# A change to a kernel

A Trainium2 kernel in raw Bass. Each change is traced through the code before it is run; then its result is given, and at the end why.

## The inputs

From the reference program:

~~~python
D_MODEL = 1024
BATCH = 1
SEQ = 1024
DEPTH = 1
CHUNK = 64
Q_BLOCK = 128
EPS = 1e-6
CONV_CH = D_MODEL
CONV_WIDTH = 31
MLA_HEADS = 8
QK_NOPE = 128
QK_ROPE = 64
V_DIM = 128
Q_LORA = D_MODEL // 4
KV_LORA = D_MODEL // 4
ROPE_THETA = 10000.0
PEER_HEADS = 8
PEER_KEYS = 128
PEER_EXPERTS = PEER_KEYS * PEER_KEYS
PEER_QDIM = 256
PEER_TOPK = 16
TOKEN_BLOCK = 128
IN_SIZES = (CONV_CH, CONV_CH, Q_LORA, KV_LORA, QK_ROPE, D_MODEL, D_MODEL)
IN_COLS = sum(IN_SIZES)
IN_SPLITS = [int(i) for i in np.cumsum(IN_SIZES)[:-1]]
kernel_name = "hybrid_conformer_mla_peer_block"
_drawn_inputs = setup_inputs
def setup_inputs(seed: int = 0) -> dict:
    key = jax.random.key(seed)
    ks = jax.random.split(key, 24)
    def nrm(k, shape, scale):
        return jax.random.normal(k, shape, dtype=jnp.float32) * scale
    def gain(k, shape):
        return 1.0 + nrm(k, shape, 0.02)
    L = DEPTH
    return {
        "x": nrm(ks[0], (BATCH, SEQ, D_MODEL), 1.0),
        "norm_mix_g": gain(ks[1], (L, D_MODEL)),
        "w_in": nrm(ks[2], (L, D_MODEL, IN_COLS), D_MODEL ** -0.5),
        "b_gate": nrm(ks[3], (L, 2, D_MODEL), 0.02),
        "conv_dw": nrm(ks[4], (L, CONV_WIDTH, CONV_CH), CONV_WIDTH ** -0.5),
        "conv_dw_b": nrm(ks[5], (L, CONV_CH), 0.02),
        "conv_ln_g": gain(ks[6], (L, CONV_CH)),
        "conv_ln_b": nrm(ks[7], (L, CONV_CH), 0.02),
        "conv_w_pw": nrm(ks[8], (L, CONV_CH, D_MODEL), CONV_CH ** -0.5),
        "q_norm_g": gain(ks[9], (L, Q_LORA)),
        "w_q_up": nrm(ks[10], (L, Q_LORA, MLA_HEADS * (QK_NOPE + QK_ROPE)), Q_LORA ** -0.5),
        "kv_norm_g": gain(ks[11], (L, KV_LORA)),
        "w_kv_up": nrm(ks[12], (L, KV_LORA, MLA_HEADS * (QK_NOPE + V_DIM)), KV_LORA ** -0.5),
        "mla_w_o": nrm(ks[13], (L, MLA_HEADS * V_DIM, D_MODEL), (MLA_HEADS * V_DIM) ** -0.5),
        "w_out": nrm(ks[14], (L, D_MODEL, D_MODEL), D_MODEL ** -0.5),
        "norm_ffn_g": gain(ks[15], (L, D_MODEL)),
        "peer_w_q": nrm(ks[16], (L, D_MODEL, PEER_HEADS * PEER_QDIM), D_MODEL ** -0.5),
        "peer_sub_keys": nrm(ks[17], (L, PEER_HEADS, 2, PEER_KEYS, PEER_QDIM // 2), (PEER_QDIM // 2) ** -0.5),
        "peer_u": nrm(ks[18], (L, PEER_EXPERTS, D_MODEL), D_MODEL ** -0.5),
        "peer_v": nrm(ks[19], (L, PEER_EXPERTS, D_MODEL), D_MODEL ** -0.5),
        "norm_final_g": gain(ks[20], (D_MODEL,)),
    }
def setup_inputs(seed=0):
    import zlib
    import numpy as np
    out = dict(_drawn_inputs(seed))
    spreads = {}
    factors = {'norm_mix_g': 6.937,
     'b_gate': 8.0,
     'conv_dw_b': 4.627,
     'conv_ln_g': 7.296,
     'conv_ln_b': 8.0,
     'q_norm_g': 8.0,
     'kv_norm_g': 8.0,
     'norm_ffn_g': 8.0,
     'peer_w_q': 3.954,
     'peer_sub_keys': 3.959,
     'peer_u': 4.358,
     'peer_v': 3.944,
     'norm_final_g': 2.951}
    for name, (base, spread) in spreads.items():
        noise = np.random.default_rng([zlib.crc32(name.encode()), seed]).standard_normal(out[name].shape)
        drawn = base * np.exp(spread * noise) if base else spread * noise
        out[name] = __import__('jax').numpy.asarray(drawn.astype(out[name].dtype))
    for name, factor in factors.items():
        out[name] = (out[name] * factor).astype(out[name].dtype)
    return out
~~~

## The kernel

This version passes the check below. Parts that the changes do not touch are left out, as marked.

~~~python
import math
import numpy as np
P = 128
D = 1024
T = 1024
KC = D // P
HALF = 512
TAPS = 31
HEADS = 8
NOPE, ROPE, VDIM = 128, 64, 128
LORA = 256
LC = LORA // P
# ... lines 13 to 22 left out
W_GATE = W_GLU + 16
W_MLAOUT = W_GATE + 16
W_CONVOUT = W_MLAOUT + 8
W_OUT = W_CONVOUT + 8
W_ROUTER = W_OUT + 8
# ... lines 28 to 32 left out
J_GATE = J_GLU + 16
J_LN_MEAN = J_GATE + 16
J_MLAOUT = J_LN_MEAN + 1
J_LN_VAR = J_MLAOUT + 4
J_CONVOUT = J_LN_VAR + 5
J_OUT = J_CONVOUT + 8
J_NORM_H = J_OUT + 8
# ... lines 40 to 46 stand in the diff
G_BLOCKS = T // G_BATCH
# ... lines 48 to 56 stand in the diff
J_NORM_OUT = J_EXP + (GROUPS - GROUPS_AHEAD) * STEP_JOBS
V_GMIX, V_BM, V_BC, V_DWB, V_LNG, V_LNB, V_QG, V_KG, V_GFFN, V_GFIN = 0, 8, 16, 24, 32, 40, 48, 50, 52, 60
V_DW = 68
V_COLS = V_DW + KC * TAPS
def build(nc, xT, wproj, whead, keysT, uT, vtab, vecs, tables, rotary, outT):
# ... lines 62 to 65 left out
    mm = nc.tensor.matmul
    base = (nc.sbuf_base + 31) // 32 * 32
    def at(name, shape, kib, dt=f32):
        return nc.alloc_sbuf_tensor_at(name, shape, dt, offset=base + int(kib * 1024))
# ... lines 70 to 73 left out
    PAD = TAPS - 1
    conv = at("conv", [P, KC, PAD + T], 64)
# ... lines 76 to 82 left out
    turned = at("turned", [ROPE, 2, HALF], 169)
    q_rope = at("q_rope", [ROPE, 2, T], 173)
    v_head = at("v_head", [P, 2, QT, VDIM], 189)
    hw_q = at("hw_q", [P, LC, 2 * P], 197.5)
    hw_kv = at("hw_kv", [P, LC, 2 * P], 199.5)
    w1_hi = at("w1_hi", [P, 2, KC, P], 113, f32r)
    w1_lo = at("w1_lo", [P, 2, KC, P], 121, f32r)
    w2_hi = at("w2_hi", [P, 2, KC, P], 145, f32r)
    w2_lo = at("w2_lo", [P, 2, KC, P], 153, f32r)
    wring = at("wring", [P, 4, KC, P], 129)
# ... lines 93 to 98 stand in the diff
    conv_sum = at("conv_sum", [P, 2, T], 189)
    tabs = at("tabs", [P, 3, P], 201.5)
    vec = at("vec", [P, V_COLS], 203)
    negmax = at("negmax", [P, 2], 204.5)
    expsum = at("expsum", [P, 2], 204.625)
    spare = at("spare", [P, 32], 204.75)
    ones, ident, iota = tabs[:, 0, :], tabs[:, 1, :], tabs[:, 2, :]
# ... lines 106 to 140 left out
    g_raw = at("g_raw", [P, 2, G_BLOCKS, GROUP * G_BATCH], 177)
# ... lines 142 to 145 left out
    ahead_hi = at("ahead_hi", [P, 2, KC, P], 8, f32r)
    ahead_lo = at("ahead_lo", [P, 2, KC, P], 16, f32r)
    ahead_out = at("ahead_out", [P, 2, T], 24)
    g_dram = nc.dram_tensor("g_dram", [G_BLOCKS, P, P * G_BATCH], f32).ap()
    h_dram = nc.dram_tensor("h_dram", [P, KC, T], f32).ap()
    gate_dram = nc.dram_tensor("gate_dram", [16, P, T], f32).ap()
    ahead_dram = nc.dram_tensor("ahead_dram", [AHEAD, P, T], f32).ap()
    ps = nc.alloc_psum_tensor("ps", [P, 4, T], f32)
# ... lines 154 to 160 stand in the diff
        centred=1, ln_ready=1, silu_ready=1, y_hi_ready=1, y_split=1, merged_ready=1, m_hi_ready=1, m_split=1, h_ready=1,
        xn_ready=1, xhi_ready=1, xlo_ready=1, wq_hi_ready=1, wq_split=1,
        shifted_ready=1, weight_exp=1, sel_ready=1, selT_ready=1, hot_ready=1,
        a_ready=1, a_hi_ready=1, a_split=1, u_hi_ready=1, u_split=1, v_hi_ready=1, v_split=1,
        final_ready=1, dve_step=1)
    S = {}
    for name, n in names.items():
        made = [nc.alloc_semaphore(f"{name}{k}" if n > 1 else name) for k in range(n)]
        S[name] = made if n > 1 else made[0]
    job_done, slot_free = S["job_done"], S["slot_free"]
    def wait_job(eng, j):
        eng.wait_ge(job_done, j + 1)
    def wait_slot(eng, j, rounds=0):
        eng.wait_ge(slot_free[j % 4], rounds + j // 4)
# ... lines 175 to 178 left out
    def w_split_place(w):
        hi, lo = (w1_hi, w1_lo) if w < W_MLAOUT else (w2_hi, w2_lo)
# ... lines 181 to 184 left out
    def _(sp):
# ... lines 186 to 198 left out
        with sp.Fori(0, 5) as i:
# ... lines 200 to 203 left out
        def gate_store(k, i=0, more=True):
            wait_read(sp, J_GATE + k, i)
            sp.dma_start(gate_dram[i * 4 + k], gate[:, k % 2]).then_inc(S["gate_out"][k % 2], 16)
            if more:
                next_w(W_GATE + k + 6, i)
        with sp.Fori(0, 3) as i:
            for k in range(4):
                gate_store(k, i)
        for k in range(12, 16):
# ... lines 213 to 226 stand in the diff
                sp.wait_ge(S["gate_used"], i * 4 + m - 1)
                load_gate(m, i)
        for m in range(4):
            branch_loads(m)
        with sp.Fori(0, 3) as i:
            for m in range(4, 8):
                branch_loads(m, i)
        next_w(W_OUT + 4)
        next_w(W_OUT + 5)
        wait_job(sp, J_OUT - 1)
        for k in range(4):
            sp.dma_start(act[:, 2 * k:2 * k + 2, :], xT[:, 2 * k:2 * k + 2, :]).then_inc(S["x_again"][k], 16)
        for w in range(W_OUT + 6, W_OUT + 12):
            next_w(w)
        wait_job(sp, J_NORM_H - 1)
# ... lines 242 to 247 left out
        def tile_ahead(n, j, i=0, step=0, jstep=0, more=True, between=None):
            if more:
                sp.wait_ge(S["u_split"], i * step + (n + 1))
                load_ahead(n + 2, i, step)
            if between:
                between()
            wait_read(sp, j, i * (jstep // 4))
            sp.dma_start(ahead_dram[i * step + n], ahead_out[:, n % 2]).then_inc(S["ahead_out"][n % 2], 16)
        load_ahead(0)
        load_ahead(1)
        def router_loads(i, h, more_w=True):
# ... lines 259 to 262 left out
            for m in range(4):
                tile_ahead(4 * h + m, J_ROUTER + R_JOBS * h + R_HIDDEN[m], i, 8, 2 * R_JOBS)
        with sp.Fori(0, 3) as i:
            router_loads(i, 0)
# ... lines 267 to 286 stand in the diff
            sp.dma_start(v_raw[:, k], vtab[e]).then_inc(S["v_in"][k], 16)
        def load_g(g, k):
            cols = g_dram.rearrange("b p (g c) -> g p b c", c=GROUP * G_BATCH)
            sp.dma_start(g_raw[:, k], cols[g]).then_inc(S["g_in"][k], 16)
        def ahead_loads(s, k, first=False):
            for n in range(GROUP):
                if not first:
# ... lines 294 to 297 left out
            load_g(s * 2 + k, k)
            for n in range(GROUP):
                if not first:
# ... lines 301 to 306 stand in the diff
            ahead_loads(s, 0)
            ahead_loads(s, 1)
        def expert_loads(s, k, more_u=True, more_g=True):
# ... lines 310 to 315 left out
            if more_u:
                for n in range(GROUP):
                    sp.wait_ge(S["u_split"], s * 4 + 2 * k + 3 + n)
                    load_u(s * 4 + (2 * k + 4 + n), n)
        load_u(AHEAD, 0)
        load_u(AHEAD + 1, 1)
        sp.wait_ge(S["a_ready"], AHEAD - GROUP)
        load_g(GROUPS_AHEAD, 0)
        for n in range(GROUP):
            sp.wait_ge(S["u_split"], AHEAD + n + 1)
            load_u(AHEAD + 2 + n, n)
        with sp.Fori(GROUPS_AHEAD // 2, GROUPS // 2 - 1) as s:
# ... lines 328 to 336 left out
    def _(pe):
        used = {"sq": 0}
        def three_passes(out, hi, lo, m_hi, m_lo, first, last_one):
            mm(out, hi, m_hi, start=first, stop=False)
            mm(out, hi, m_lo, start=False, stop=False)
            return mm(out, lo, m_hi, start=False, stop=last_one)
        def project(j, w, in_hi, in_lo, i=0, by_chunk=None):
# ... lines 344 to 346 left out
            for half in range(2):
                cols = slice(half * HALF, (half + 1) * HALF)
                for c in range(KC):
                    if by_chunk and half == 0:
                        pe.wait_ge(by_chunk, c + 1)
                    last = three_passes(ps[:, j % 4, cols], hi[:, c, :], lo[:, c, :], in_hi[:, c, cols],
                                        in_lo[:, c, cols], c == 0, c == KC - 1)
            last.then_inc(job_done, 1)
# ... lines 355 to 377 stand in the diff
            j, w = J_LATENT + k, W_LATENT + k
            if j >= 4:
                wait_slot(pe, j)
            pe.wait_ge(S["w_split"], w + 1)
            hi, lo = w_split_place(w)
            for half in range(2):
                cols = slice(half * HALF, (half + 1) * HALF)
                for c in range(KC):
                    if k == 0 and half == 0:
                        pe.wait_ge(S["xlo_ready"], c + 1)
                    last = three_passes(ps[:, j % 4, cols], hi[:, c, :], lo[:, c, :], in_hi[:, c, cols],
                                        in_lo[:, c, cols], c == 0, c == KC - 1)
            last.then_inc(job_done, 1)
        ones_sum(J_NORM_Q, square_tiles(LC))
        ones_sum(J_NORM_KV, square_tiles(LC))
        with pe.Fori(0, 8) as i:
            for k in range(4):
                project(J_GLU + k, W_GLU + k, in_hi, in_lo, i)
        unit_bank, out_bank = ps[:, 3, 0:HALF], ps[:, 3, HALF:T]
        def unit(s, par, u, wait_free=True):
# ... lines 398 to 403 left out
            half = u % 2
            if u < 6:
                w, first, tile = ((hw_q, P, 0), (hw_q, 0, 0), (hw_kv, 0, 2))[u // 2]
                for c in range(LC):
                    last = mm(unit_bank, w[:, c, first:first + P], latent[:, tile + c, half * HALF:(half + 1) * HALF],
                              start=c == 0, stop=c == LC - 1)
            else:
                for t in range(QT // 2):
                    tok = slice(half * HALF + t * P, half * HALF + (t + 1) * P)
                    for c in range(LC):
                        last = mm(unit_bank[:, t * P:(t + 1) * P], latent[:, 2 + c, tok], hw_kv[:, c, P:2 * P],
                                  start=c == 0, stop=c == LC - 1)
            last.then_inc(S["unit_done"], 1)
        def scores(s, par, i):
# ... lines 418 to 420 left out
            rows = slice(i * P, (i + 1) * P)
            width = (i + 1) * P
            for c0 in range(0, width, HALF):
                cols = slice(c0, min(width, c0 + HALF))
                mm(ps[:, i % 2, cols], q_nope[:, par, rows], k_nope[:, par, cols], start=True, stop=False)
                last = mm(ps[:, i % 2, cols], q_rope[:, par, rows], k_rope[:, cols], start=False, stop=True)
            last.then_inc(S["s_ready"], 1)
        def attention_step(s, par, i, has_next=True):
# ... lines 429 to 431 left out
            for b in range(i + 1):
                last = nc.tensor.transpose(ps[:, 2, b * P:(b + 1) * P], probs[:, i % 2, b * P:(b + 1) * P], ident)
# ... lines 434 to 446 left out
            for b in range(i + 1):
                last = mm(out_bank[:, (i % 4) * P:(i % 4 + 1) * P], v_head[:, par, b, :], probsT[:, i % 2, b, :],
# ... lines 449 to 452 left out
        for j in range(J_LN_MEAN - 4, J_LN_MEAN):
# ... lines 454 to 458 left out
        with pe.Fori(0, HEADS // 2 - 1) as s:
            for par in range(2):
                for i in range(QT):
                    attention_step(s, par, i)
# ... lines 463 to 473 stand in the diff
            for k in range(4):
                project(J_CONVOUT + k, W_CONVOUT + k, in_hi, in_lo, i, S["y_split"] if k == 0 else None)
# ... lines 476 to 482 stand in the diff
                last = three_passes(ps[:, j % 4, cols], hi[:, c, :], lo[:, c, :],
                                    x_hi[:, c, cols], x_lo[:, c, cols], c == 0, c == KC - 1)
            return last
        pe.wait_ge(S["xlo_ready"], 2 * KC)
        pe.wait_ge(S["keys_in"], 16)
        with pe.Fori(0, HEADS) as h:
            def queries(k):
                j = J_ROUTER + R_QUERY + k
                wait_slot(pe, j, h * 2)
                pe.wait_ge(S["wq_split"], h * 2 + k + 1)
                for half in range(2):
                    last = hidden_half(j, wq_hi[:, k], wq_lo[:, k], half)
                last.then_inc(job_done, 1)
            def key_scores(k):
                j = J_ROUTER + R_SCORE + k
                wait_slot(pe, j, h * 2)
                wait_read(pe, J_ROUTER + R_QUERY + k, h * 2)
                for t in range(QT):
                    last = mm(ps[:, j % 4, t * P:(t + 1) * P], query[:, k, t * P:(t + 1) * P],
                              keys[:, bass.ds(h * 2 + k, 1), :].rearrange("p a k -> p (a k)"), start=True, stop=True)
                last.then_inc(job_done, 1)
            def hidden_ahead(m):
                j = J_ROUTER + R_HIDDEN[m]
                wait_slot(pe, j, h * 2)
                pe.wait_ge(S["u_split"], h * 4 + m + 1)
                for half in range(2):
                    last = hidden_half(j, ahead_hi[:, m % 2], ahead_lo[:, m % 2], half)
                last.then_inc(job_done, 1)
            queries(0)
            queries(1)
            hidden_ahead(0)
            key_scores(0)
            key_scores(1)
# ... lines 516 to 521 stand in the diff
            wait_slot(pe, j)
            for t in range(QT):
                last = nc.tensor.transpose(ps[:, j % 4, t * P:(t + 1) * P], sel[:, n, t, :], ident)
            last.then_inc(job_done, 1)
        with pe.Fori(0, G_BLOCKS // 2) as i:
            for q in range(4):
                def g_job(r):
                    j = J_G + 5 * q + r
                    wait_slot(pe, j, i * (G_JOBS // 4))
                    pe.wait_ge(S["hot_ready"], i * 16 + (4 * q + r + 1))
                    for t in range(G_TOK):
                        last = mm(ps[:, j % 4, t * P:(t + 1) * P], hot2[:, r % 2, t, :], hot1[:, r % 2, t, :],
                                  start=True, stop=True)
                    last.then_inc(job_done, 1)
                j = J_G + 5 * q + 4
# ... lines 537 to 547 stand in the diff
            hidden_half(j, u_hi[:, e], u_lo[:, e], 1).then_inc(job_done, 1)
        def value_job(j, rounds, hi, lo, place, c):
            wait_slot(pe, j, rounds)
            for half in range(2):
                cols = slice(half * HALF, (half + 1) * HALF)
                for n in range(GROUP):
                    feats = slice(c * P, (c + 1) * P)
                    last = three_passes(ps[:, j % 4, cols], hi[:, n, feats], lo[:, n, feats],
                                        a_hi[:, place, n, cols], a_lo[:, place, n, cols], n == 0, n == GROUP - 1)
            last.then_inc(job_done, 1)
        def expert_step(s, k, has_next=True):
            j = J_STEP + STEP_JOBS * k
            if has_next:
                for n in range(GROUP):
                    pe.wait_ge(S["u_split"], s * 4 + 2 * k + 3 + n)
# ... lines 563 to 568 left out
        with pe.Fori(0, GROUPS_AHEAD // 2) as s:
            for k, (hi, lo) in enumerate(((v_hi, v_lo), (v_hi_odd, v_lo_odd))):
                pe.wait_ge(S["v_split"], s * 4 + 2 * k + 2)
                pe.wait_ge(S["a_split"], s * 4 + 2 * k + 2)
                for c in range(KC):
                    value_job(J_AHEAD + KC * k + c, s * 4, hi, lo, k, c)
        for n in range(GROUP):
            pe.wait_ge(S["u_split"], AHEAD + n + 1)
            hidden_job(J_EXP + n, 0, n)
        with pe.Fori(GROUPS_AHEAD // 2, GROUPS // 2 - 1) as s:
            expert_step(s, 0)
# ... lines 580 to 586 stand in the diff
        count = {"sq": 0, "rstd": 0}
        def square(tile):
            n = count["sq"]
            count["sq"] += 1
            if n >= 2:
                sc.wait_ge(S["sq_used"], n - 1)
            fn(squares[:, n % 2, :], tile, ACT.Square).then_inc(S["sq_ready"], 1)
        def root():
            count["rstd"] += 1
            sc.wait_ge(S["var_ready"], count["rstd"])
            fn(rstd[:], rstd[:], ACT.Sqrt).then_inc(S["rstd_ready"], 1)
        def w_hi_copy(w, i=0):
            sc.wait_ge(S["w_in"][w % 4], i * 16 + (w // 4 + 1) * 16)
            fn(flat(w_split_place(w)[0]), flat(wring[:, w % 4]), ACT.Copy).then_inc(S["w_hi_ready"], 1)
        def normed_hi(hi, first):
            for c in range(KC):
                sc.wait_ge(S["xn_ready"], first + c + 1)
                fn(hi[:, c, :], gate[:, c % 2, :], ACT.Copy).then_inc(S["xhi_ready"], 1)
# ... lines 605 to 608 left out
        w_hi_copy(0)
        w_hi_copy(1)
# ... lines 611 to 613 left out
        for k in range(5):
            j = J_LATENT + k
            wait_job(sc, j)
            w_hi_copy(k + 2)
            if k < 4:
                square(ps[:, j % 4, :])
                fn(latent[:, k, :], ps[:, j % 4, :], ACT.Copy).then_inc(slot_free[j % 4], 1)
        root()
        root()
        with sc.Fori(0, 4) as i:
            for n in range(2):
# ... lines 625 to 627 left out
                fn(gate[:, n, :], ps[:, j % 4, :], ACT.Sigmoid).then_inc(slot_free[j % 4], 1)
                w_hi_copy(W_GLU + 2 * n + 2, i)
                wait_job(sc, i * 4 + (j + 1))
                fn(conv[:, bass.ds(i * 2 + n, 1), PAD:].rearrange("p a t -> p (a t)"), ps[:, (j + 1) % 4, :],
                   ACT.Copy).then_inc(slot_free[(j + 1) % 4], 1)
                w_hi_copy(W_GLU + 2 * n + 3, i)
        def gate_job(k, i=0, more=True):
            wait_job(sc, i * 4 + (J_GATE + k))
            if k >= 2:
                sc.wait_ge(S["gate_out"][k % 2], i * 32 + 16 * (k // 2))
            else:
                sc.wait_ge(S["u_ready"], 2 + KC - 1 + k)
            fn(gate[:, k % 2, :], ps[:, (J_GATE + k) % 4, :], ACT.Sigmoid,
               bias=vec[:, bass.ds(i * 4 + (V_BM + k), 1)]).then_inc(slot_free[(J_GATE + k) % 4], 1)
            if more:
                w_hi_copy(W_GATE + k + 2, i)
        for k in range(4):
            gate_job(k)
        with sc.Fori(0, 2) as i:
            for k in range(4, 8):
                gate_job(k, i)
        for k in range(12, 16):
            gate_job(k, more=k < 14)
        def unit_copy(s, par, u):
# ... lines 652 to 654 left out
            half = slice((u % 2) * HALF, (u % 2 + 1) * HALF)
            out = (q_nope[:, par, half], k_nope[:, par, half],
                   v_head[:, par, (u % 2) * 4:(u % 2 + 1) * 4, :].rearrange("p t v -> p (t v)"))[u // 2 - 1]
            fn(out, ps[:, 3, 0:HALF], ACT.Copy, scale=SCALE if u < 4 else 1.0).then_inc(S["unit_read"], 1)
        def exps(s, par, i):
# ... lines 660 to 664 left out
            fn(probs[:, i % 2, 0:width], ps[:, i % 2, 0:width], ACT.Exp, bias=negmax[:, i % 2:i % 2 + 1],
               accum_out=expsum[:, i % 2:i % 2 + 1]).then_inc(S["exp_ready"], 1)
        def copy_out(s, par, part):
            sc.wait_ge(S["pv_done"], s * 16 + (par * 8 + 4 * part + 4))
            cols = slice(part * HALF, (part + 1) * HALF)
            fn(in_hi[:, bass.ds(s * 2 + par, 1), cols].rearrange("p a t -> p (a t)"), ps[:, 3, HALF:T],
               ACT.Copy).then_inc(S["o_copied"], 1)
        def attention_step(s, par, i, has_next=True, first=False):
# ... lines 673 to 680 left out
            if i == 0 and not first:
# ... lines 682 to 684 left out
            fn(probsT[:, i % 2, 0:i + 1, :].rearrange("p b k -> p (b k)"), ps[:, 2, 0:width],
# ... lines 686 to 688 left out
        sc.nop().then_inc(S["pt_copied"], 1)
        for u in range(8):
            if u == 6:
                sc.wait_ge(S["conv_ready"], KC)
            unit_copy(0, 0, u)
        exps(0, 0, 0)
        for par in range(2):
            for i in range(QT):
                attention_step(0, par, i, first=par + i == 0)
        with sc.Fori(1, HEADS // 2 - 1) as s:
            for par in range(2):
                for i in range(QT):
                    attention_step(s, par, i)
        for par in range(2):
            for i in range(QT):
                attention_step(HEADS // 2 - 1, par, i, has_next=par == 0)
# ... lines 705 to 722 stand in the diff
            w_hi_copy(W_MLAOUT + c + 2)
        for c in range(KC):
            sc.wait_ge(S["ln_ready"], c + 1)
            fn(conv[:, c, PAD:], conv[:, c, PAD:], ACT.Silu, scale=vec[:, V_LNG + c:V_LNG + c + 1],
               bias=vec[:, V_LNB + c:V_LNB + c + 1]).then_inc(S["silu_ready"], 1)
        wait_job(sc, J_MLAOUT + 7)
        w_hi_copy(W_CONVOUT)
        wait_job(sc, J_MLAOUT + 8)
        sc.wait_ge(S["silu_ready"], KC)
        for c in range(KC):
            fn(in_hi[:, c, :], conv[:, c, PAD:], ACT.Copy).then_inc(S["y_hi_ready"], 1)
            if c == 0:
                w_hi_copy(W_CONVOUT + 1)
        for c in range(KC):
            wait_job(sc, J_CONVOUT + c)
# ... lines 738 to 747 stand in the diff
        normed_hi(x_hi, KC)
        def split_wq(n, i=0):
            w = W_ROUTER + n
            sc.wait_ge(S["w_in"][w % 4], i * 16 + (w // 4 + 1) * 16)
            fn(flat(wq_hi[:, n % 2]), flat(wring[:, w % 4]), ACT.Copy).then_inc(S["wq_hi_ready"], 1)
        def ahead_hi_copy(e, i=0, step=0):
            sc.wait_ge(S["u_in"][e % 2], i * (8 * step) + (e // 2 + 1) * 16)
            fn(flat(ahead_hi[:, e % 2]), flat(ahead_raw[:, e % 2]), ACT.Copy).then_inc(S["u_hi_ready"], 1)
        def ahead_gelu(e, j, i=0, step=0, jstep=0, more=True):
            wait_job(sc, i * jstep + j)
            if e >= 2 or not isinstance(i, int):
                sc.wait_ge(S["ahead_out"][e % 2], i * (8 * step) + e // 2 * 16)
            fn(ahead_out[:, e % 2, :], ps[:, j % 4, :], ACT.Gelu_apprx_tanh).then_inc(slot_free[j % 4], 1)
            if more:
                ahead_hi_copy(e + 2, i, step)
        def router_head(i, h, more_w=True):
            for k in range(2):
                j = J_ROUTER + R_JOBS * h + R_QUERY + k
                wait_job(sc, i * (2 * R_JOBS) + j)
                fn(query[:, k, :], ps[:, j % 4, :], ACT.Copy).then_inc(slot_free[j % 4], 1)
                if more_w:
                    split_wq(2 * h + k + 2, i)
            for m in range(4):
                ahead_gelu(4 * h + m, J_ROUTER + R_JOBS * h + R_HIDDEN[m], i, 8, 2 * R_JOBS)
# ... lines 772 to 778 left out
        router_head(0, 1)
        with sc.Fori(1, 3) as i:
            router_head(i, 0)
# ... lines 782 to 792 stand in the diff
                    sc.wait_ge(S["g_out"][b], i * 16)
                for r in range(4):
                    j = J_G + 5 * q + r
                    wait_job(sc, i * G_JOBS + j)
# ... lines 797 to 807 stand in the diff
        def gelu(j, s, e):
            wait_job(sc, s * 20 + j)
            sc.wait_ge(S["a_split"], s * 4 + e - 1)
            fn(hidden[:, e % 2, :], ps[:, j % 4, :], ACT.Gelu_apprx_tanh).then_inc(slot_free[j % 4], 1)
        def a_hi_copy(s, e, place):
            sc.wait_ge(S["a_ready"], s * 4 + e + 1)
            fn(a_hi[:, place, e % 2, :], hidden[:, e % 2, :], ACT.Copy).then_inc(S["a_hi_ready"], 1)
        def v_hi_copy(s, e, place=v_hi):
            sc.wait_ge(S["v_in"][e % 2], s * 32 + (e // 2 + 1) * 16)
            fn(place[:, e % 2, :], v_raw[:, e % 2, :], ACT.Copy).then_inc(S["v_hi_ready"], 1)
        def ahead_group(s, k):
            for n in range(GROUP):
# ... lines 820 to 826 stand in the diff
                wait_job(sc, s * (2 * KC) + (J_AHEAD + KC * k - KC - 1))
                ahead_group(s, k)
        def expert_step(s, k, has_next=True, more_u=True):
            wait_job(sc, s * 20 + (J_STEP + STEP_JOBS * k - 1))
            for n in range(GROUP):
                v_hi_copy(s, 2 * k + n)
            if has_next:
# ... lines 834 to 838 left out
                for n in range(GROUP):
                    a_hi_copy(s, 2 * k + 2 + n, (k + 1) % 2)
        wait_job(sc, J_EXP - 1)
        u_hi_copy(AHEAD, 0)
        u_hi_copy(AHEAD + 1, 1)
        for n in range(GROUP):
            gelu(J_EXP + n, 0, AHEAD + n)
            u_hi_copy(AHEAD + 2 + n, n)
        for n in range(GROUP):
            a_hi_copy(0, AHEAD + n, 0)
        with sc.Fori(GROUPS_AHEAD // 2, GROUPS // 2 - 1) as s:
# ... lines 850 to 853 left out
        for c in range(KC):
            wait_read(sc, J_NORM_OUT - KC + c)
# ... lines 856 to 858 left out
    def _(pool):
# ... lines 860 to 863 left out
        def ahead_lo_sub(e, i=0, step=0):
            pool.wait_ge(S["u_hi_ready"], i * step + e + 1)
            nc.gpsimd.tensor_tensor(flat(ahead_lo[:, e % 2]), flat(ahead_raw[:, e % 2]), flat(ahead_hi[:, e % 2]),
                                    ALU.subtract).then_inc(S["u_split"], 1)
        def router_head(i, h, more_w=True):
# ... lines 869 to 871 left out
            for m in range(4):
                ahead_lo_sub(4 * h + m + 2, i, 8)
        def w_lo_sub(w, i=0, step=4):
            pool.wait_ge(S["w_hi_ready"], i * step + (w + 1))
            hi, lo = w_split_place(w)
            nc.gpsimd.tensor_tensor(flat(lo), flat(wring[:, w % 4]), flat(hi), ALU.subtract).then_inc(S["w_split"], 1)
        for w in range(W_GLU + 2):
            w_lo_sub(w)
        with pool.Fori(0, 4) as i:
            for n in range(2):
                w_lo_sub(W_GLU + 2 * n + 2, i)
                j = J_GLU + 2 * n
                wait_read(pool, j, i)
                wait_read(pool, j + 1, i)
                out = conv[:, bass.ds(i * 2 + n, 1), PAD:].rearrange("p a t -> p (a t)")
                nc.gpsimd.tensor_tensor(out, out, gate[:, n, :], ALU.mult).then_inc(S["u_ready"], 1)
# ... lines 888 to 896 stand in the diff
        ahead_lo_sub(1)
        with pool.Fori(0, 3) as i:
            router_head(i, 0)
# ... lines 900 to 908 stand in the diff
        step = S["dve_step"]
        chain = {"base": 0, "n": 0}
        def link(ins, back=0):
# ... lines 912 to 922 left out
        def rstd_of(j, width):
            wait_job(v, j)
            dv.tensor_scalar(rstd[:], ps[:, j % 4, :], 1.0 / width, EPS, ALU.mult, ALU.add).then_inc(slot_free[j % 4], 1)
            wait_read(v, j)
            dv.reciprocal(rstd[:], rstd[:]).then_inc(S["var_ready"], 1)
            count["norm"] += 1
            v.wait_ge(S["rstd_ready"], count["norm"])
        v.wait_ge(S["consts_in"], 48)
        def normed_split(src, gain, lo, hi, first):
            for c in range(KC):
                if c >= 2:
                    v.wait_ge(S["xlo_ready"], first + c - 1)
                dv.scalar_tensor_tensor(gate[:, c % 2, :], src[:, c, :], vec[:, gain + c:gain + c + 1], rstd[:],
                                        ALU.mult, ALU.mult).then_inc(S["xn_ready"], 1)
                if c >= 1:
                    lo_sub(lo, hi, first, c - 1)
            lo_sub(lo, hi, first, KC - 1)
            v.wait_ge(S["xlo_ready"], first + KC)
        def lo_sub(lo, hi, first, c):
            v.wait_ge(S["xhi_ready"], first + c + 1)
            v.wait_ge(S["xn_ready"], first + c + 1)
            dv.tensor_tensor(lo[:, c, :], gate[:, c % 2, :], hi[:, c, :], ALU.subtract).then_inc(S["xlo_ready"], 1)
# ... lines 945 to 948 left out
        v.nop().then_inc(S["u_ready"], 2)
        link(dv.memset(conv[:, :, 0:PAD], 0.0))
        j = J_LATENT + 4
        wait_job(v, j)
        dv.tensor_tensor(conv_sum[0:ROPE, 0, :], ps[0:ROPE, j % 4, :], rot[0:ROPE, :], ALU.mult)
        dv.tensor_tensor(conv_sum[0:ROPE, 1, :], ps[ROPE:P, j % 4, :], rot[ROPE:P, :],
                         ALU.mult).then_inc(slot_free[j % 4], 1)
        wait_read(v, j)
        dv.tensor_tensor(k_rope[:], conv_sum[0:ROPE, 0, :], conv_sum[0:ROPE, 1, :],
                         ALU.add).then_inc(S["krope_ready"], 1)
        for lat, (j, g) in enumerate(((J_NORM_Q, V_QG), (J_NORM_KV, V_KG))):
            rstd_of(j, LORA)
            for c in range(LC):
# ... lines 962 to 964 left out
        with v.Fori(0, 4) as i:
            end = enter_loop(i, 2 * TAPS)
            v.wait_ge(S["u_ready"], i * 2 + 4)
            def tile(n, k):
                return conv[:, bass.ds(i * 2 + n, 1), k:k + T].rearrange("p a t -> p (a t)")
            def tap(n, k):
                return vec[:, bass.ds(i * (2 * TAPS) + (V_DW + n * TAPS + k), 1)]
            for k in range(TAPS):
                for n in range(2):
                    if k == 0:
                        ins = dv.tensor_scalar(conv_sum[:, n, :], tile(n, 0), tap(n, 0),
                                               vec[:, bass.ds(i * 2 + (V_DWB + n), 1)], ALU.mult, ALU.add)
                    else:
                        out = tile(n, PAD) if k == PAD else conv_sum[:, n, :]
                        ins = dv.scalar_tensor_tensor(out, tile(n, k), tap(n, k), conv_sum[:, n, :],
                                                      ALU.mult, ALU.add)
                    link(ins, back=1)
            v.wait_ge(step, chain["base"] + chain["n"])
            v.nop().then_inc(S["conv_ready"], 2)
        leave_loop(end, 2 * TAPS, 4)
        def turn(s, par, u):
            v.wait_ge(S["unit_done"], s * 16 + (par * 8 + u + 1))
            half = slice(u * HALF, (u + 1) * HALF)
            for n in range(2):
                part = slice(n * ROPE, (n + 1) * ROPE)
                ins = dv.scalar_tensor_tensor(turned[:, n, :], ps[part, 3, 0:HALF], SCALE, rot[part, half],
                                              ALU.mult, ALU.mult)
            link(ins)
            v.nop().then_inc(S["unit_read"], 1)
            dv.tensor_tensor(q_rope[:, par, half], turned[:, 0, :], turned[:, 1, :],
                             ALU.add).then_inc(S["q_rope_ready"], 1)
            v.wait_ge(S["q_rope_ready"], s * 4 + (par * 2 + u + 1))
        def row_max(s, par, i):
            width = (i + 1) * P
            v.wait_ge(S["s_ready"], s * 16 + (par * 8 + i + 1))
            link(dv.memset(ps[0:CHUNK, i % 2, width - CHUNK:width], -1e30))
            dv.tensor_reduce(negmax[:, i % 2:i % 2 + 1], ps[:, i % 2, 0:width], AX.X, ALU.max,
                             negate=True).then_inc(S["max_ready"], 1)
        def split_out(s, par, part):
            v.wait_ge(S["o_copied"], s * 4 + (par * 2 + part + 1))
            cols = slice(part * HALF, (part + 1) * HALF)
            out = [x[:, bass.ds(s * 2 + par, 1), cols].rearrange("p a t -> p (a t)") for x in (in_lo, in_hi)]
            dv.tensor_tensor(out[0], ps[:, 3, HALF:T], out[1], ALU.subtract).then_inc(S["o_split"], 1)
# ... lines 1008 to 1024 left out
        v.nop().then_inc(S["o_split"], 1)
# ... lines 1026 to 1044 left out
        def mla_branch(c):
# ... lines 1046 to 1051 left out
            v.nop().then_inc(S["gate_used"], 1)
        wait_job(v, J_LN_MEAN)
        dv.tensor_scalar(rstd[:], ps[:, J_LN_MEAN % 4, :], 1.0 / D, None,
                         ALU.mult).then_inc(slot_free[J_LN_MEAN % 4], 1)
        wait_read(v, J_LN_MEAN)
        for c in range(KC):
            dv.tensor_tensor(conv[:, c, PAD:], conv[:, c, PAD:], rstd[:], ALU.subtract).then_inc(S["centred"], 1)
# ... lines 1059 to 1061 left out
        for c in range(KC):
            dv.tensor_tensor(conv[:, c, PAD:], conv[:, c, PAD:], rstd[:], ALU.mult).then_inc(S["ln_ready"], 1)
        for c in range(4, KC):
            mla_branch(c)
        for c in range(KC):
            v.wait_ge(S["y_hi_ready"], c + 1)
            dv.tensor_tensor(in_lo[:, c, :], conv[:, c, PAD:], in_hi[:, c, :], ALU.subtract).then_inc(S["y_split"], 1)
        v.wait_ge(S["y_split"], KC)
        for c in range(KC):
# ... lines 1071 to 1076 left out
            dv.tensor_tensor(merged[:, c, :], merged[:, c, :], gate[:, c % 2, :],
                             ALU.add).then_inc(S["merged_ready"], 1)
            v.wait_ge(S["merged_ready"], c + 1)
            v.nop().then_inc(S["gate_used"], 1)
            v.wait_ge(S["m_hi_ready"], c + 1)
            dv.tensor_tensor(m_lo[:, c, :], merged[:, c, :], m_hi[:, c, :], ALU.subtract).then_inc(S["m_split"], 1)
        for c in range(KC):
# ... lines 1084 to 1086 left out
            dv.tensor_tensor(act[:, c, :], ps[:, j % 4, :], act[:, c, :], ALU.add).then_inc(slot_free[j % 4], 1)
            wait_read(v, j)
            v.nop().then_inc(S["h_ready"], 1)
# ... lines 1090 to 1100 left out
        with v.Fori(0, HEADS) as h:
            end = enter_loop(h, 25)
            for k in range(2):
                j = J_ROUTER + R_SCORE + k
                wait_job(v, h * R_JOBS + j)
# ... lines 1106 to 1116 left out
                v.nop().then_inc(slot_free[j % 4], 1)
# ... lines 1118 to 1165 left out
        for n in range(3):
            wait_read(v, J_SEL + n)
        with v.Fori(0, G_BLOCKS // 2) as i:
            for q in range(4):
                for r in range(4):
                    wait_job(v, i * G_JOBS + (J_G + 5 * q + r - (2 if r >= 2 else 3)))
# ... lines 1172 to 1177 left out
        def u_lo_sub(s, e):
            v.wait_ge(S["u_hi_ready"], s * 4 + e + 1)
            k = e % 2
            dv.tensor_tensor(flat(u_lo[:, k]), flat(u_raw[:, k]), flat(u_hi[:, k]), ALU.subtract).then_inc(S["u_split"], 1)
# ... lines 1182 to 1212 left out
        def accumulate(s, j, rounds, before):
            for c in range(KC):
# ... lines 1215 to 1217 left out
                dv.tensor_tensor(act[:, c, :], ps[:, (j + c) % 4, :], act[:, c, :],
                                 ALU.add).then_inc(slot_free[(j + c) % 4], 1)
        def ahead_group(s, k):
            for n in range(GROUP):
                v_lo_sub(s, 2 * k + n, v_hi_odd if k else v_hi, v_lo_odd if k else v_lo)
            for n in range(GROUP):
                weigh(None, s, 2 * k + n)
            for n in range(GROUP):
                a_lo_sub(s, 2 * k + n, k)
# ... lines 1227 to 1255 left out
def kernel(**inputs):
# ... lines 1257 to 1265 left out
    at = 2 * D
# ... lines 1267 to 1289 left out
    def cols(x):
# ... lines 1291 to 1309 left out
~~~

## The check

Each version is built for the chip and then run in the instruction-level simulator with its race detector on. The run must end, and the outputs must be finite and agree with the reference within bounds. A version can fail by a data race, a semaphore race, a deadlock, NaN or inf, wrong values, a read of memory that it has not written, or a refusal by the build. The simulator fills memory that was never written with NaN and refuses most reads of bytes that still belong to an earlier tile.

## Change 1, to the kernel above

~~~diff
--- before.py
+++ after.py
@@ -40,7 +40,8 @@
 J_ROUTER = J_NORM_H + 1
 R_JOBS = 8
 R_QUERY, R_SCORE, R_HIDDEN = 0, 3, (2, 5, 6, 7)
-J_SEL = J_ROUTER + 8 * R_JOBS
+ROUTER_AHEAD = 34
+J_SEL = J_ROUTER + 8 * R_JOBS + 2
 J_G = J_SEL + 3
 G_TOK = 8
 G_BATCH = 64
@@ -48,9 +49,10 @@
 G_JOBS = 20
 GROUP = 2
 GROUPS = EXPERT_TILES // GROUP
-AHEAD = 64
+AHEAD = ROUTER_AHEAD + 2 * G_BLOCKS + 2
 GROUPS_AHEAD = AHEAD // GROUP
-J_AHEAD = J_G + G_BLOCKS // 2 * G_JOBS
+J_BEHIND_G = J_G + G_BLOCKS // 2 * G_JOBS
+J_AHEAD = J_BEHIND_G + 2
 STEP_JOBS = GROUP + KC
 J_EXP = J_AHEAD + GROUPS_AHEAD * KC
 J_STEP = J_EXP + GROUP - STEP_JOBS * GROUPS_AHEAD
@@ -93,6 +95,7 @@
     latent = at("latent", [P, 4, T], 145)
     k_rope = at("k_rope", [ROPE, T], 161)
     rot = at("rot", [P, T], 165)
+    total = at("total", [P, T], 161)
     rstd = at("rstd", [P, T], 169)
     squares = at("squares", [P, 2, T], 173)
     gate = at("gate", [P, 2, T], 181)
@@ -154,7 +157,7 @@
     names = dict(
         consts_in=1, x_in=4, x_again=4, w_in=4, hw_q_in=1, hw_kv_in=1, unit_done=1, unit_read=1, q_rope_ready=1, keys_in=1, u_in=2, v_in=2, g_in=2, g_out=2, y_out=1, h_out=1, h_in=1, ahead_out=2, hid_in=2,
         job_done=1, slot_free=4,
-        sq_ready=1, sq_used=1, var_ready=1, rstd_ready=1,
+        sq_ready=1, sq_used=1, add_done=1, var_ready=1, rstd_ready=1,
         lat_normed=1, krope_ready=1,
         w_hi_ready=1, w_split=1, gate_out=2, gate_in=2, gate_used=1, u_ready=1, conv_ready=1,
         s_ready=1, max_ready=1, exp_ready=1, p_ready=1, pt_ready=1, pt_copied=1, pv_done=1, o_copied=1, o_split=1,
@@ -213,14 +216,15 @@
             gate_store(k, more=k < 14)
         def load_gate(n, i=0):
             sp.dma_start(gate[:, n % 2], gate_dram[i * 4 + n]).then_inc(S["gate_in"][n % 2], 16)
-        for k in range(2):
-            sp.wait_ge(S["gate_out"][k], 16 * 8)
-            load_gate(k)
+        sp.wait_ge(S["gate_out"][0], 16 * 8)
+        load_gate(0)
         with sp.Fori(1, HEADS) as h:
             sp.wait_ge(S["unit_done"], h * 8 - 4)
             sp.dma_start(flat(hw_q[:]), whead[h, 0]).then_inc(S["hw_q_in"], 16)
             sp.wait_ge(S["unit_done"], h * 8)
             sp.dma_start(flat(hw_kv[:]), whead[h, 1]).then_inc(S["hw_kv_in"], 16)
+        wait_job(sp, J_LN_MEAN)
+        load_gate(1)
         def branch_loads(m, i=0):
             next_w(W_MLAOUT + 4 + m, i)
             if m >= 2:
@@ -267,20 +271,20 @@
             router_loads(i, 1)
         router_loads(3, 0, more_w=False)
         router_loads(3, 1, more_w=False)
-        def g_loads(i, last=False):
+        for m in range(2):
+            tile_ahead(ROUTER_AHEAD - 2 + m, J_SEL - 2 + m)
+        def g_loads(i):
             for q in range(4):
                 def g_store():
                     wait_read(sp, J_G + 5 * q + 3, i * (G_JOBS // 4))
                     sp.dma_start(g_dram[i * 2 + q // 2],
                                  gblock[:, q // 2].rearrange("p a t -> p (a t)")).then_inc(S["g_out"][q // 2], 16)
-                tile_ahead(AHEAD // 2 + q, J_G + 5 * q + 4, i, 4, G_JOBS, more=not (last and q >= 2),
-                           between=g_store if q % 2 else None)
-        with sp.Fori(0, G_BLOCKS // 2 - 1) as i:
+                tile_ahead(ROUTER_AHEAD + q, J_G + 5 * q + 4, i, 4, G_JOBS, between=g_store if q % 2 else None)
+        with sp.Fori(0, G_BLOCKS // 2) as i:
             g_loads(i)
-        g_loads(G_BLOCKS // 2 - 1, last=True)
         for k in range(2):
             sp.wait_ge(S["g_out"][k], 16 * G_BLOCKS // 2)
-            sp.wait_ge(S["ahead_out"][k], 16 * AHEAD // 2)
+            sp.wait_ge(S["ahead_out"][k], 16 * (AHEAD // 2 - 1))
         def load_u(e, k):
             sp.dma_start(flat(u_raw[:, k]), uT[e]).then_inc(S["u_in"][k], 16)
         def load_v(e, k):
@@ -301,6 +305,10 @@
                     sp.wait_ge(S["a_split"], s * 4 + 2 * k - 1 + n)
                 sp.dma_start(hidden[:, n], ahead_dram[s * 4 + (2 * k + n)]).then_inc(S["hid_in"][n], 16)
         ahead_loads(0, 0, first=True)
+        for m in range(2):
+            tile_ahead(AHEAD - 2 + m, J_BEHIND_G + m, more=False)
+        for k in range(2):
+            sp.wait_ge(S["ahead_out"][k], 16 * AHEAD // 2)
         sp.dma_start(act[:], h_dram).then_inc(S["h_in"], 16)
         ahead_loads(0, 1)
         with sp.Fori(1, GROUPS_AHEAD // 2) as s:
@@ -355,23 +363,26 @@
         def ones_sum(j, tiles):
             if j >= 4:
                 wait_slot(pe, j)
-            for n, (sem, value, tile, after) in enumerate(tiles):
-                pe.wait_ge(sem, value)
+            for n, (ready, tile) in enumerate(tiles):
+                pe.wait_ge(S["sq_ready"], ready)
                 for half in range(2):
                     cols = slice(half * HALF, (half + 1) * HALF)
                     last = mm(ps[:, j % 4, cols], ones, tile[:, cols], start=n == 0, stop=n == len(tiles) - 1,
                               skip_group_check=True)
-                if after is not None:
-                    last.then_inc(after, 1)
-            if tiles[-1][3] is None:
-                last.then_inc(job_done, 1)
-            else:
-                pe.wait_ge(tiles[-1][3], used["sq"])
-                pe.nop().then_inc(job_done, 1)
+                last.then_inc(S["sq_used"], 1)
+            pe.wait_ge(S["sq_used"], used["sq"])
+            pe.nop().then_inc(job_done, 1)
+        def total_sum(j, adds, tile):
+            wait_slot(pe, j)
+            pe.wait_ge(S["add_done"], adds)
+            for half in range(2):
+                cols = slice(half * HALF, (half + 1) * HALF)
+                last = mm(ps[:, j % 4, cols], ones, tile[:, cols], start=True, stop=True)
+            last.then_inc(job_done, 1)
         def square_tiles(n):
             first = used["sq"]
             used["sq"] += n
-            return [(S["sq_ready"], k + 1, squares[:, k % 2, :], S["sq_used"]) for k in range(first, first + n)]
+            return [(k + 1, squares[:, k % 2, :]) for k in range(first, first + n)]
         pe.wait_ge(S["consts_in"], 48)
         ones_sum(J_NORM_X, square_tiles(KC))
         for k in range(5):
@@ -463,11 +474,11 @@
         for par in range(2):
             for i in range(QT):
                 attention_step(HEADS // 2 - 1, par, i, has_next=par == 0)
-        ones_sum(J_LN_MEAN, [(S["conv_ready"], KC, conv[:, c, PAD:], None) for c in range(KC)])
+        total_sum(J_LN_MEAN, KC - 1, gate[:, 1, :])
         pe.wait_ge(S["o_split"], 2 * HEADS + 1)
         for c in range(4):
             project(J_MLAOUT + c, W_MLAOUT + c, in_hi, in_lo)
-        ones_sum(J_LN_VAR, square_tiles(KC))
+        total_sum(J_LN_VAR, 2 * KC - 1, total)
         for c in range(4, KC):
             project(J_MLAOUT + c + 1, W_MLAOUT + c, in_hi, in_lo)
         with pe.Fori(0, 2) as i:
@@ -476,7 +487,7 @@
         with pe.Fori(0, 2) as i:
             for k in range(4):
                 project(J_OUT + k, W_OUT + k, m_hi, m_lo, i, S["m_split"] if k == 0 else None)
-        ones_sum(J_NORM_H, square_tiles(KC))
+        total_sum(J_NORM_H, 3 * KC - 1, total)
         def hidden_half(j, hi, lo, half):
             cols = slice(half * HALF, (half + 1) * HALF)
             for c in range(KC):
@@ -516,6 +527,14 @@
             hidden_ahead(1)
             hidden_ahead(2)
             hidden_ahead(3)
+        def hidden_single(j, n):
+            wait_slot(pe, j)
+            pe.wait_ge(S["u_split"], n + 1)
+            for half in range(2):
+                last = hidden_half(j, ahead_hi[:, n % 2], ahead_lo[:, n % 2], half)
+            last.then_inc(job_done, 1)
+        for m in range(2):
+            hidden_single(J_SEL - 2 + m, ROUTER_AHEAD - 2 + m)
         pe.wait_ge(S["sel_ready"], HEADS)
         for n in range(3):
             j = J_SEL + n
@@ -537,11 +556,13 @@
                 g_job(0)
                 g_job(1)
                 wait_slot(pe, j, i * (G_JOBS // 4))
-                pe.wait_ge(S["u_split"], i * 4 + (AHEAD // 2 + q + 1))
+                pe.wait_ge(S["u_split"], i * 4 + (ROUTER_AHEAD + q + 1))
                 hidden_half(j, ahead_hi[:, q % 2], ahead_lo[:, q % 2], 0)
                 g_job(2)
                 g_job(3)
                 hidden_half(j, ahead_hi[:, q % 2], ahead_lo[:, q % 2], 1).then_inc(job_done, 1)
+        for m in range(2):
+            hidden_single(J_BEHIND_G + m, AHEAD - 2 + m)
         def hidden_job(j, s, e):
             wait_slot(pe, j, s * 5)
             hidden_half(j, u_hi[:, e], u_lo[:, e], 0)
@@ -580,7 +601,7 @@
             expert_step(s, 1)
         expert_step(GROUPS // 2 - 1, 0)
         expert_step(GROUPS // 2 - 1, 1, has_next=False)
-        ones_sum(J_NORM_OUT, square_tiles(KC))
+        total_sum(J_NORM_OUT, 4 * KC - 1, total)
     @block.scalar
     def _(sc):
         fn = nc.scalar.activation
@@ -705,18 +726,18 @@
         copy_out(HEADS // 2 - 1, 1, 1)
         w_hi_copy(W_MLAOUT)
         w_hi_copy(W_MLAOUT + 1)
-        for c in range(3):
-            wait_job(sc, J_MLAOUT + c)
-            w_hi_copy(W_MLAOUT + c + 2)
         def centred_square(c):
             sc.wait_ge(S["centred"], c + 1)
             square(conv[:, c, PAD:])
-        centred_square(0)
-        centred_square(1)
-        wait_job(sc, J_MLAOUT + 3)
-        w_hi_copy(W_MLAOUT + 5)
-        for c in range(2, KC):
+        for c in range(4):
             centred_square(c)
+        wait_job(sc, J_MLAOUT)
+        w_hi_copy(W_MLAOUT + 2)
+        for c in range(4, KC):
+            centred_square(c)
+        for c in range(1, 4):
+            wait_job(sc, J_MLAOUT + c)
+            w_hi_copy(W_MLAOUT + c + 2)
         root()
         for c in range(4, 6):
             wait_job(sc, J_MLAOUT + 1 + c)
@@ -738,10 +759,10 @@
             w_hi_copy(W_CONVOUT + c + 2)
             sc.wait_ge(S["merged_ready"], c + 1)
             fn(m_hi[:, c, :], merged[:, c, :], ACT.Copy).then_inc(S["m_hi_ready"], 1)
-        for c in range(KC - 2):
-            wait_job(sc, J_OUT + c)
-            w_hi_copy(W_OUT + c + 2)
-        for c in range(KC):
+        for c in range(KC):
+            if c < KC - 2:
+                wait_job(sc, J_OUT + c)
+                w_hi_copy(W_OUT + c + 2)
             sc.wait_ge(S["h_ready"], c + 1)
             square(act[:, c, :])
         root()
@@ -782,11 +803,13 @@
             router_head(i, 1)
         router_head(3, 0)
         router_head(3, 1, more_w=False)
+        for m in range(2):
+            ahead_gelu(ROUTER_AHEAD - 2 + m, J_SEL - 2 + m)
         for n in range(3):
             j = J_SEL + n
             wait_job(sc, j)
             fn(selT[:, n, :], ps[:, j % 4, :], ACT.Copy).then_inc(slot_free[j % 4], 1)
-        def g_blocks(i, first=False, last=False):
+        def g_blocks(i, first=False):
             for q in range(4):
                 b = q // 2
                 if q % 2 == 0 and not first:
@@ -797,11 +820,10 @@
                     tok = slice(G_TOK * (4 * (q % 2) + r), G_TOK * (4 * (q % 2) + r + 1))
                     fn(gblock[:, b, :, tok].rearrange("p a t -> p t a"),
                        ps[:, j % 4, :].rearrange("p (t a) -> p t a", a=P), ACT.Copy).then_inc(slot_free[j % 4], 1)
-                ahead_gelu(AHEAD // 2 + q, J_G + 5 * q + 4, i, 4, G_JOBS, more=not (last and q >= 2))
+                ahead_gelu(ROUTER_AHEAD + q, J_G + 5 * q + 4, i, 4, G_JOBS)
         g_blocks(0, first=True)
-        with sc.Fori(1, G_BLOCKS // 2 - 1) as i:
+        with sc.Fori(1, G_BLOCKS // 2) as i:
             g_blocks(i)
-        g_blocks(G_BLOCKS // 2 - 1, last=True)
         def u_hi_copy(e, k, s=0):
             sc.wait_ge(S["u_in"][k], s * 32 + (e // 2 + 1) * 16)
             fn(flat(u_hi[:, k]), flat(u_raw[:, k]), ACT.Copy).then_inc(S["u_hi_ready"], 1)
@@ -820,7 +842,12 @@
                 v_hi_copy(s, 2 * k + n, v_hi_odd if k else v_hi)
             for n in range(GROUP):
                 a_hi_copy(s, 2 * k + n, k)
-        ahead_group(0, 0)
+        v_hi_copy(0, 0)
+        v_hi_copy(0, 1)
+        ahead_gelu(AHEAD - 2, J_BEHIND_G, more=False)
+        a_hi_copy(0, 0, 0)
+        a_hi_copy(0, 1, 0)
+        ahead_gelu(AHEAD - 1, J_BEHIND_G + 1, more=False)
         ahead_group(0, 1)
         with sc.Fori(1, GROUPS_AHEAD // 2) as s:
             for k in range(2):
@@ -888,9 +915,37 @@
                 w_lo_sub(W_GLU + 2 * n + 3, i)
         for w in range(W_GATE + 2, W_MLAOUT):
             w_lo_sub(w)
-        with pool.Fori(0, 6) as i:
-            for w in range(W_MLAOUT, W_MLAOUT + 4):
-                w_lo_sub(w, i)
+        added = {"tiles": 0, "squares": 8 + 2 * LC}
+        def add(out, first, second):
+            if added["tiles"]:
+                pool.wait_ge(S["add_done"], added["tiles"])
+            added["tiles"] += 1
+            nc.gpsimd.tensor_tensor(out, first, second, ALU.add).then_inc(S["add_done"], 1)
+        def add_square(c):
+            added["squares"] += 1
+            n = added["squares"]
+            pool.wait_ge(S["sq_ready"], n)
+            if c:
+                first = squares[:, (n - 2) % 2, :] if c == 1 else total[:]
+                add(total[:], first, squares[:, (n - 1) % 2, :])
+                pool.wait_ge(S["add_done"], added["tiles"])
+                pool.nop().then_inc(S["sq_used"], 2 if c == 1 else 1)
+        pool.wait_ge(S["gate_out"][1], 16 * 8)
+        for c in range(1, KC):
+            pool.wait_ge(S["conv_ready"], (c // 2 + 1) * 2)
+            add(gate[:, 1, :], gate[:, 1, :] if c > 1 else conv[:, 0, PAD:], conv[:, c, PAD:])
+        w_lo_sub(W_MLAOUT)
+        w_lo_sub(W_MLAOUT + 1)
+        for c in range(KC):
+            if c == 4:
+                w_lo_sub(W_MLAOUT + 2)
+            add_square(c)
+        for w in range(W_MLAOUT + 3, W_OUT + 2):
+            w_lo_sub(w)
+        for c in range(KC):
+            if c < KC - 2:
+                w_lo_sub(W_OUT + 2 + c)
+            add_square(c)
         wq_lo_sub(0)
         wq_lo_sub(1)
         ahead_lo_sub(0)
@@ -900,9 +955,11 @@
             router_head(i, 1)
         router_head(3, 0)
         router_head(3, 1, more_w=False)
-        with pool.Fori(0, (AHEAD - 34) // 2) as i:
+        with pool.Fori(0, (AHEAD - ROUTER_AHEAD) // 2) as i:
             for k in range(2):
-                ahead_lo_sub(34 + k, i, 2)
+                ahead_lo_sub(ROUTER_AHEAD + k, i, 2)
+        for c in range(KC):
+            add_square(c)
     @block.vector
     def _(v):
         dv = nc.vector
~~~

### Trace

1. Hunks in order.
- Constants: `ROUTER_AHEAD = 34`, `J_SEL` moves up by 2, `AHEAD` becomes 34 + 2*16 + 2 = 68 (`G_BLOCKS` = 1024/64 = 16), and `J_AHEAD` gains 2 jobs `J_BEHIND_G`.
- `total`: new SBUF name, [P, T] fp32 at 161 KiB. New semaphore `add_done`.
- SP: `load_gate(1)` moves behind `wait_job(sp, J_LN_MEAN)`; two single ahead tiles before `J_SEL` and two after the G jobs; the `ahead_out` thresholds change.
- PE: `ones_sum` keeps only the squares path; `total_sum(j, adds, tile)` is one ones-matmul per half after a wait on `add_done`. It serves J_LN_MEAN (tile `gate[:, 1, :]`), J_LN_VAR, J_NORM_H and J_NORM_OUT (tile `total`). `hidden_single` is new.
- ACT: the centred squares and `w_hi_copy` calls are reordered, squares of `act` are interleaved with the W_OUT copies, and ahead gelus are added.
- Pool: `add`, `add_square`, the mean adds, and split `w_lo_sub` loops.

2. Memory of `total`. It takes 1024*4 = 4 KiB, 161 to 165. `latent` is 16 KiB from 145 and ends at 161; `rot` starts at 165; `w2_lo` is 8 KiB from 153 and ends at 161. Among printed names only `k_rope` shares these bytes. Does an add write `total` while attention reads `k_rope`? The first write follows `pool.wait_ge(S["sq_ready"], n)` with n = 14. That square follows `centred`, which follows J_LN_MEAN, which PE runs after its last `attention_step`. The order holds there. Names placed in the left-out lines cannot be judged for the later phases.

3. Mean accumulation in `gate[:, 1, :]`. Could the first add overwrite a gate still being stored? `pool.wait_ge(S["gate_out"][1], 16 * 8)` covers all eight odd stores, 8*16 = 128. The conv reads: c=1 waits `conv_ready` >= 2, c=2 and 3 wait 4, c=7 waits 8; the Vector loop adds 2 per trip over four trips, after its wait on `step`. Each add waits for the previous one through `add_done`. Operands are all in SBUF, legal for Pool.

4. Reuse of `gate[:, 1, :]`. `load_gate(1)` follows `wait_job(sp, J_LN_MEAN)`; the job is incremented by the second half's matmul. The Trainium skill's TensorE page states that matmuls complete in program order, so both reads are finished by then. The Vector subtraction that rewrites `conv` also waits for that job, hence for all the mean adds. The moved wait does not starve SP's weights: `gate_store` had already queued up to `W_GATE + 19` = `W_MLAOUT + 3`.

5. The mean threshold. `for c in range(1, KC)` makes 7 adds. PE waits `total_sum(J_LN_MEAN, KC - 1, ...)` = 7. This matches, so J_LN_MEAN runs.

6. The square ring. ACT's count before the centred squares is 8 + 4 = 12, equal to `"squares": 8 + 2 * LC`. `add_square(0)` waits `sq_ready` >= 13 and increments nothing. `add_square(1)`: n = 14, reads `squares[:, 0]` and `squares[:, 1]`, writes `total`, then `sq_used` += 2, reaching 14. `add_square(2)`: n = 15, reads `squares[:, 0]`, `sq_used` 15. On ACT, square index 14 waits `sq_used` >= 13 and index 15 waits 14, so the pair is released together. Index 19, the last, waits 18; Pool reaches 18 at c=5. No ring stall arises.

7. Interleaving with weights. Pool does `W_MLAOUT`, `+1`, squares 0 to 3, then `W_MLAOUT + 2`. ACT does those two copies, centred 0 to 3, then `wait_job(sc, J_MLAOUT)` and the copy of `W_MLAOUT + 2`. J_MLAOUT needs `w_split` for `W_MLAOUT`, already given, and J_LN_MEAN done. So Pool reaches `add_square(4)` to `add_square(7)`, all satisfied by ACT.

8. The variance threshold: how many increments can `add_done` have at this point? `add` contains the only printed increment, and it is a new semaphore that unchanged lines cannot know. Inside `add_square` the call stands under `if c:`, so c=0 makes none and c=1 to 7 make 7. Running count: 7 after the mean, 8 at c=1, 9 at c=2, and 14 at c=7. PE waits `total_sum(J_LN_VAR, 2 * KC - 1, total)` = 15. The count is one short.

9. Might c=1 count twice? Its `2 if c == 1 else 1` applies to `sq_used`, not to `add_done`; the two starting squares are merged by one tensor_tensor. So 14 stands, and the constant 15 would need eight adds per square round.

10. Can a later add supply the fifteenth without PE? The next `add` is `add_square(1)` in the loop after `for w in range(W_MLAOUT + 3, W_OUT + 2): w_lo_sub(w)`. Pool there waits `w_hi_ready` for each weight. ACT supplies `W_MLAOUT + 3` to `+5` after jobs J_MLAOUT+1 to +3, which complete. Then ACT meets `root()`, waiting for a `var_ready` that the Vector engine's `rstd_of` posts only after the variance job; the exact call is in left-out lines. Even past it, `for c in range(4, 6)` waits `wait_job(sc, J_MLAOUT + 1 + c)`, i.e. J_MLAOUT+5, and J_LN_VAR = J_MLAOUT + 4. PE issues that job only after J_LN_VAR. So `w_hi_ready` for `W_MLAOUT + 6` never comes, Pool never reaches the fifteenth add, and PE waits for ever. The cycle is PE on Pool, Pool on ACT, ACT on PE.

11. The later thresholds show the same offset: J_NORM_H asks 23 against 21 adds, J_NORM_OUT asks 31 against 28.

12. Remaining places. `J_AHEAD` shifts by 4 relative to `J_ROUTER`, so its PSUM banks are unchanged; `J_SEL` and `J_G` shift by 2 and index banks and `slot_free` by `j % 4` throughout the printed lines. Ahead tiles: 34 to 65 in the G jobs, 66 and 67 after; `ahead_out` per parity reaches 16*33 before the last pair and 16*34 after, as the two SP waits ask. `W_OUT` low copies: 3 + 5 + 16 accounts for all 24 weights from `W_MLAOUT`. The final pool adds after the ahead copies are never reached.

13. Weighing. The new accesses to `gate[:, 1, :]`, `squares` and `total` before the stall are ordered by the lines quoted, and no operand there is illegal. The stall at J_LN_VAR depends on no schedule: 14 increments can never meet a wait for 15, and PE itself stands before every route to another increment. The forecast is that the run stops there, or that a build check finds the cycle.

Verdict before the run: it deadlocks (chance of passing: 3 in 100).

### Result

The version deadlocked.

~~~text
DeadlockException: Deadlock detected!
simulate(): machine quiescent with 36 timeline(s) still parked — deadlock:
  core 0 I-12527: parked on SemWait { wait: SyncWait { sync_type: semaphore, id: 147, ant_name: Some("w_split"), wait_mode: sem_ge_reg, wait_value: None, wait_reg: Some("SP_tmp_371") }, receive_overhead_ns: 0 }
  core 0 I-2397: parked on SemWait { wait: SyncWait { sync_type: semaphore, id: 141, ant_name: Some("add_done"), wait_mode: sem_ge_imm, wait_value: Some(15), wait_reg: None }, receive_overhead_ns: 29 }
  core 0 I-5891: parked on SemWait { wait: SyncWait { sync_type: semaphore, id: 142, ant_name: Some("var_ready"), wait_mode: sem_ge_imm, wait_value: Some(4), wait_reg: None }, receive_overhead_ns: 8 }
  core 0 I-6831: parked on SemWait { wait: SyncWait { sync_type: semaphore, id: 146, ant_name: Some("w_hi_ready"), wait_mode: sem_ge_imm, wait_value: Some(44), wait_reg: None }, receive_overhead_ns: 35 }
[cut]
~~~

## Trying a fix

Step 8 found it: the message's `add_done` wait for 15 is PE's at J_LN_VAR, where only 14 adds exist. Each round adds KC - 1 times, so the waits must be 14, 21 and 28; step 11's two later thresholds carry the same slip and need mending too.

~~~diff
--- before.py
+++ after.py
@@ -479,5 +479,5 @@
         for c in range(4):
             project(J_MLAOUT + c, W_MLAOUT + c, in_hi, in_lo)
-        total_sum(J_LN_VAR, 2 * KC - 1, total)
+        total_sum(J_LN_VAR, 2 * (KC - 1), total)
         for c in range(4, KC):
             project(J_MLAOUT + c + 1, W_MLAOUT + c, in_hi, in_lo)
@@ -488,5 +488,5 @@
             for k in range(4):
                 project(J_OUT + k, W_OUT + k, m_hi, m_lo, i, S["m_split"] if k == 0 else None)
-        total_sum(J_NORM_H, 3 * KC - 1, total)
+        total_sum(J_NORM_H, 3 * (KC - 1), total)
         def hidden_half(j, hi, lo, half):
             cols = slice(half * HALF, (half + 1) * HALF)
@@ -602,5 +602,5 @@
         expert_step(GROUPS // 2 - 1, 0)
         expert_step(GROUPS // 2 - 1, 1, has_next=False)
-        total_sum(J_NORM_OUT, 4 * KC - 1, total)
+        total_sum(J_NORM_OUT, 4 * (KC - 1), total)
     @block.scalar
     def _(sc):
~~~

The three waits now equal the adds issued by the end of each round, so each matmul reads a complete `total` and none waits for an add behind itself. The first stall hid every later phase: the extra ahead jobs, their counts in left-out lines, and whatever names share 161 to 165 KiB when the last `total` is written. The printed counts agree, so a pass is likelier than not. Chance of passing: 72 in 100.

The patched version passed the check.

The run confirms that 14, 21 and 28 are counts that the adds reach, and that the phases behind the first stall pass the check; the patched version was not run on a chip. No run tested the two later thresholds apart. The patch cures the fault: each wait equals the chained adds made so far, and it adds no order and gives up nothing of the change. The printed lines show no further place to mend.

## Why change 1 failed

A wait on a count that no reachable increment supplies never ends. The rule comes from the code: `add` holds the only printed increment of `add_done`, and the missing one lies behind the waiting PE.

Before the change these sums needed no such constant. `square_tiles` drew both the `sq_ready` values and `used["sq"]` from one running count, and the mean waited for `conv_ready` at `KC`. A chip would hang too, by the same arithmetic of semaphores (not run).

The trace in hindsight. The forecast of a deadlock was right, and steps 8 and 10 decided it. Step 10 leaned on left-out Vector lines for the call of `rstd_of` that would post this `var_ready`; the message settles that ACT is parked there.

Step 12's "3 + 5 + 16 accounts for all 24 weights" has the right total and can be read as a grouping by matrix, but it is not the code's grouping. Pool makes 3 low copies before the range, `range(W_MLAOUT + 3, W_OUT + 2)` makes 15, and the last loop 6: 3 + 15 + 6 = 24.

Step 11's later shortfalls, 23 against 21 and 31 against 28, are real, but its words "the same offset" are false: the waits exceed the adds by 1, then 2, then 3, since each round of squares makes 7 adds where the thresholds count 8. Step 2's doubt about `total` beside left-out names could not be settled by the failing run, which stopped earlier; the patched version ran the later phases and passed, so the check found no clash there.

To carry over. When a wait counts another engine's increments, count the increments actually made per round, first-element case included, and check whether the missing one lies behind the waiting engine.
